# A change to a kernel

A Trainium2 kernel in Tile. Each change is traced through the code before it is run; then its result is given, and at the end why.

## The inputs

From the reference program:

~~~python
D_MODEL = 1024
BATCH = 1
SEQ = 512
DEPTH = 1
PLE_DIM = 256
MLA_HEADS = 8
MLA_NOPE_DIM = 64
MLA_ROPE_DIM = 32
MLA_V_DIM = 64
Q_LORA_RANK = 384
KV_LORA_RANK = 256
SB_HEADS = 8
SB_HEAD_DIM = 64
MLA_WIDTH = MLA_HEADS * MLA_V_DIM
SB_WIDTH = SB_HEADS * SB_HEAD_DIM
MIX_WIDTH = MLA_WIDTH + SB_WIDTH
IN_SPLITS = (Q_LORA_RANK,
             Q_LORA_RANK + KV_LORA_RANK,
             Q_LORA_RANK + KV_LORA_RANK + MLA_ROPE_DIM,
             Q_LORA_RANK + KV_LORA_RANK + MLA_ROPE_DIM + SB_WIDTH,
             Q_LORA_RANK + KV_LORA_RANK + MLA_ROPE_DIM + 2 * SB_WIDTH)
IN_COLS = Q_LORA_RANK + KV_LORA_RANK + MLA_ROPE_DIM + 3 * SB_WIDTH
ROPE_THETA = 10000.0
Q_BLOCK = 128
N_EXPERTS = 32
TOP_K = 4
D_FF = 1024
SWIGLU_LIMIT = 7.0
SWIGLU_ALPHA = 1.702
EXPERT_BLOCK = 128
RMS_EPS = 1e-6
MAX_POS_OFFSET = 4096
kernel_name = "hybrid_mla_stickbreak_moe_ple"
_drawn_inputs = setup_inputs
def setup_inputs(seed: int = 0) -> dict:
    key = jax.random.key(seed)
    ks = jax.random.split(key, 24)
    def nrm(k, shape, scale):
        return jax.random.normal(k, shape, jnp.float32) * scale
    def gain(k, shape):
        return 1.0 + 0.05 * jax.random.normal(k, shape, jnp.float32)
    offsets = jax.random.randint(ks[2], (BATCH, 1), 0, MAX_POS_OFFSET, dtype=jnp.int32)
    positions = offsets + jnp.arange(SEQ, dtype=jnp.int32)[None, :]
    return {
        'x': nrm(ks[0], (BATCH, SEQ, D_MODEL), 1.0),
        'p': nrm(ks[1], (DEPTH, BATCH, SEQ, PLE_DIM), 1.0),
        'positions': positions,
        'w_in': nrm(ks[3], (DEPTH, D_MODEL, IN_COLS), D_MODEL ** -0.5),
        'g_attn': gain(ks[4], (DEPTH, D_MODEL)),
        'g_cq': gain(ks[5], (DEPTH, Q_LORA_RANK)),
        'w_uq': nrm(ks[6], (DEPTH, Q_LORA_RANK, MLA_HEADS * (MLA_NOPE_DIM + MLA_ROPE_DIM)), Q_LORA_RANK ** -0.5),
        'g_ckv': gain(ks[7], (DEPTH, KV_LORA_RANK)),
        'w_ukv': nrm(ks[8], (DEPTH, KV_LORA_RANK, MLA_HEADS * (MLA_NOPE_DIM + MLA_V_DIM)), KV_LORA_RANK ** -0.5),
        'g_out_mla': gain(ks[9], (DEPTH, MLA_WIDTH)),
        'g_out_sb': gain(ks[10], (DEPTH, SB_WIDTH)),
        'w_o': nrm(ks[11], (DEPTH, MIX_WIDTH, D_MODEL), MIX_WIDTH ** -0.5),
        'g_moe': gain(ks[12], (DEPTH, D_MODEL)),
        'w_router': nrm(ks[13], (DEPTH, D_MODEL, N_EXPERTS), D_MODEL ** -0.5),
        'b_router': nrm(ks[14], (DEPTH, N_EXPERTS), 0.01),
        'w_gu': nrm(ks[15], (DEPTH, N_EXPERTS, D_MODEL, 2 * D_FF), D_MODEL ** -0.5),
        'b_gu': nrm(ks[16], (DEPTH, N_EXPERTS, 2 * D_FF), 0.01),
        'w_dn': nrm(ks[17], (DEPTH, N_EXPERTS, D_FF, D_MODEL), D_FF ** -0.5),
        'b_dn': nrm(ks[18], (DEPTH, N_EXPERTS, D_MODEL), 0.01),
        'g_ple': gain(ks[19], (DEPTH, D_MODEL)),
        'w_ple_gate': nrm(ks[20], (DEPTH, D_MODEL, D_MODEL), D_MODEL ** -0.5),
        'w_ple_proj': nrm(ks[21], (DEPTH, PLE_DIM, D_MODEL), PLE_DIM ** -0.5),
        'g_final': gain(ks[22], (D_MODEL,)),
    }
def setup_inputs(seed=0):
    import zlib
    import numpy as np
    out = dict(_drawn_inputs(seed))
    spreads = {}
    factors = {'b_router': 2.859, 'b_gu': 8.0, 'b_dn': 8.0, 'g_ple': 8.0}
    for name, (base, spread) in spreads.items():
        noise = np.random.default_rng([zlib.crc32(name.encode()), seed]).standard_normal(out[name].shape)
        drawn = base * np.exp(spread * noise) if base else spread * noise
        out[name] = __import__('jax').numpy.asarray(drawn.astype(out[name].dtype))
    for name, factor in factors.items():
        out[name] = (out[name] * factor).astype(out[name].dtype)
    return out
~~~

## The kernel

This version passes the check below. Parts that the changes do not touch are left out, as marked.

~~~python
import math
from contextlib import ExitStack
import concourse.bass as bass
import concourse.tile as tile
from concourse import mybir
from concourse.bass import ds
from concourse._compat import with_exitstack
F32 = mybir.dt.float32
F16 = mybir.dt.float16
BF16 = mybir.dt.bfloat16
I32 = mybir.dt.int32
U32 = mybir.dt.uint32
# ... lines 13 to 16 left out
P = 128
D = 1024
SEQ = 512
NT = SEQ // P
KD = D // P
NE = 32
# ... lines 23 to 28 left out
CAPS = [128, 128] + [128] * 4 + [112] * 2 + [96] * 4 + [80] * 6 + [72] * 2 + [64] * 12
MAXBLK = 48
SHIFT = 1200
RUNS = [0, 1]
for _i in range(15):
    RUNS += [2 + _i, 31 - _i]
@with_exitstack
def hybrid_layer(ctx: ExitStack, tc: tile.TileContext, x, p, positions, w_in, g_attn, g_cq, w_uq, g_ckv,
                 w_ukv, g_out_mla, g_out_sb, w_o, g_moe, w_router, b_router, w_gu, b_gu, w_dn, b_dn,
                 g_ple, w_ple_gate, w_ple_proj, g_final, out):
    nc = tc.nc
    V, A, G, PE, SY = nc.vector, nc.scalar, nc.gpsimd, nc.tensor, nc.sync
    def bc(ap, n):
        return ap.to_broadcast(n)
    x, out = x[0], out[0]
    p = p[0, 0]
    w_in, w_uq, w_ukv, w_o = w_in[0], w_uq[0], w_ukv[0], w_o[0]
    w_gu, b_gu, w_dn, b_dn = w_gu[0], b_gu[0], w_dn[0], b_dn[0]
    cst = ctx.enter_context(tc.tile_pool(name="cst", bufs=1))
# ... lines 48 to 57 stand in the diff
    pm = att.enter_context(tc.tile_pool(name="pm", bufs=2, space=PSUM, reuse_waits="tile"))
    def tmp32():
        return ap_.tile([P, 512], F32, name="t32", tag="t32", bufs=6)
    def load(name, ap, kk, n, eng=None, pool=None):
        r = (pool or rawp).tile([P, 4096], F32, name="raw", tag="raw")
        v = r[:, :kk * n].rearrange("p (k n) -> p k n", k=kk)
        if ap is not None:
            (eng or SY).dma_start(v, ap)
        return v
    def split_pieces(v, n):
        t = hlp.tile([P, 2, 4096], F16, name="whl", tag="raw")
        hv, lv = (t[:, q].rearrange("p (k n) -> p k n", k=v.shape[1]) for q in range(2))
        w = v.shape[2] // n
        for m in range(n):
            q = slice(m * w, (m + 1) * w)
# ... lines 73 to 75 left out
    def split(v, scales=None, pool=None):
        kk, n = v.shape[1], v.shape[2]
        t = (pool or hlp).tile([P, 2, 4096], F16, name="whl", tag="raw")
        hv, lv = (t[:, q, :kk * n].rearrange("p (k n) -> p k n", k=kk) for q in range(2))
        if scales is None:
            for k in range(0, kk, -(-kk // 2)):
                q = slice(k, min(kk, k + -(-kk // 2)))
                A.activation(hv[:, q], v[:, q], AF.Copy, scale=SW)
                V.scalar_tensor_tensor(lv[:, q], v[:, q], SW, hv[:, q], op0=OP.mult, op1=OP.subtract)
        else:
            for k in range(kk):
                A.activation(hv[:, k], v[:, k], AF.Copy, scale=scales[:, k:k + 1])
                V.scalar_tensor_tensor(lv[:, k], v[:, k], scales[:, k:k + 1], hv[:, k], op0=OP.mult,
                                       op1=OP.subtract)
        return hv, lv
    def kview(ap):
        return ap.rearrange("(k p) f -> p k f", p=P)
    acc = cst.tile([P, NT, D], F32, name="acc")
    xv = x.rearrange("(i p) d -> p i d", p=P)
    for i in range(NT):
        SY.dma_start(acc[:, i], xv[:, i])
    wiv = kview(w_in)
    r_qs = load("qs", None, KD, 512)
    for m in range(4):
        SY.dma_start(r_qs[:, :, m * P:(m + 1) * P], wiv[:, :, 672 + m * P:672 + (m + 1) * P])
    posi = ap_.tile([NT, 2 * P], I32, name="posi", tag="t16h", bufs=T16)[:, :P]
    A.dma_start(posi, positions[0].rearrange("(i p) -> i p", p=P))
    t_ = tmp32()
    rows, jp, posr = t_[:48, :P], t_[:, P:2 * P], t_[:NT, 2 * P:3 * P]
    r0 = 0
    gcol = {}
    for name, g in (("attn", g_attn), ("cq", g_cq), ("ckv", g_ckv), ("om", g_out_mla), ("os", g_out_sb),
                    ("moe", g_moe), ("ple", g_ple)):
# ... lines 109 to 117 left out
    identb = ap_.tile([P, P], BF16, name="identb")
    V.tensor_copy(identb, identf)
    cmask = ap_.tile([P, P], BF16, name="cmask")
    V.tensor_scalar(cmask, jp, 0.0, NEG, op0=OP.is_gt, op1=OP.mult)
    smask = ap_.tile([P, P], BF16, name="smask")
    V.tensor_scalar(smask, jp, 0.0, NEG, op0=OP.is_le, op1=OP.mult)
    ntri = ap_.tile([P, P], F16, name="ntri")
# ... lines 125 to 129 left out
    before = cst.tile([P, P], F16, name="before")
    V.tensor_scalar(before, jp, 0.0, None, op0=OP.is_gt)
    slots = cst.tile([P, P], F16, name="slots")
    G.iota(slots, pattern=[[1, P]], base=-SHIFT, channel_multiplier=0, allow_small_or_imprecise_dtypes=True)
# ... lines 134 to 139 left out
    freq = ap_.tile([P, 16], F32, name="freq")
# ... lines 141 to 144 left out
    def rstd_of(ss, n, mul=1.0, name="rs"):
        w = ss.shape[1]
        r = small.tile([P, w], F32, name=name, bufs=4)
# ... lines 148 to 175 left out
    post = small.tile([P, NT], F32, name="post")
    V.tensor_copy(post, pps[:, :NT])
    t_ = tmp32()
    ang, nrd = (t_[:, q * 64:(q + 1) * 64].rearrange("p (i f) -> p i f", i=NT) for q in range(2))
# ... lines 180 to 190 left out
    sin_t = ap_.tile([P, NT, 16], F32, name="sin_t")
# ... lines 192 to 194 left out
    cos_t = ap_.tile([P, NT, 16], F32, name="cos_t")
    sin_i = A.activation(cos_t, ang, AF.Sin)
    junk = cst.tile([P, D], BF16, name="junk")
    epsc = cst.tile([P, 1], F32, name="epsc")
    V.memset(epsc, EPS)
    xs2 = [s8p.tile([P, 2, D], F32, name="xs", tag="s8") for _ in range(2)]
    xs = [xs2[i // 2][:, i % 2] for i in range(NT)]
    for i in range(NT):
        ss = small.tile([P, 1], F32, name="ss", bufs=4)
        A.activation(junk, acc[:, i], AF.Square, accum_out=ss)
        sq_ = A.activation(ss, ss, AF.Sqrt, scale=1.0 / D, bias=epsc)
        r = small.tile([P, 1], F32, name="rx", bufs=4)
        V.reciprocal(r, ss)
        V.tensor_scalar(xs[i], acc[:, i], r, None, op0=OP.mult)
    pl_ = A.preload_act_table_set("natural_log_exp_and_others")
# ... lines 210 to 217 stand in the diff
            PE.transpose(ps[:, i * P:(i + 1) * P], xs[i][:, k * P:(k + 1) * P], identf)
        hl(uTh[:, k], uTl[:, k], ps, gc("attn")[:, k:k + 1])
    sqh = s8p.tile([P, 8, SEQ], F16, name="sqh", tag="s8")
    sql = s8p.tile([P, 8, SEQ], F16, name="sql", tag="s8")
    def sb_unit(w, off, m, scale):
        ps = mmp()
        for k in range(KD):
            mm3(ps, w[0][:, k, m * P:(m + 1) * P], w[1][:, k, m * P:(m + 1) * P], uTh[:, k], uTl[:, k],
                k == 0, k == KD - 1)
        hl(sqh[:, off + m], sql[:, off + m], ps, scale / S)
    def tok_proj(ps, ah, al, w, c0, c1):
        kk = w[0].shape[1]
        for k in range(kk):
# ... lines 231 to 252 stand in the diff
        V.tensor_scalar(cs[:, :n], cs[:, :n], r, None, op0=OP.mult)
        if nr:
            V.tensor_scalar(kr[:, i], ps[:, n:n + nr], 1.0 / S, None, op0=OP.mult)
            rope(kr[:, i:i + 1], i, 1)
        def rest():
            tp = ptp()
            for k in range(n // P):
                PE.transpose(tp[:, k * P:(k + 1) * P], cs[:, k * P:(k + 1) * P], identf)
            hl(tk(th, i), tk(tl, i), tp[:, :n].rearrange("p (k t) -> p k t", t=P), SX)
        return rest
    def rope(x12, i, h):
        cb = cos_t[:, i:i + 1].to_broadcast([P, h, 16])
        sb = sin_t[:, i:i + 1].to_broadcast([P, h, 16])
        t = small.tile([P, 2, 8, 16], F32, name="rt")
        x1, x2 = x12[:, :, :16], x12[:, :, 16:]
        t1, t2 = t[:, 0, :h], t[:, 1, :h]
        V.tensor_tensor(t1, x2, sb, op=OP.mult)
        V.tensor_tensor(t2, x1, sb, op=OP.mult)
        V.tensor_tensor(x1, x1, cb, op=OP.mult)
        V.tensor_tensor(x2, x2, cb, op=OP.mult)
        V.tensor_tensor(x1, x1, t1, op=OP.subtract)
        V.tensor_tensor(x2, x2, t2, op=OP.add)
    wrt = ap_.tile([P, KD, NE], F32, name="wrt")
    SY.dma_start(wrt, kview(w_router[0]))
    brt = ap_.tile([P, NE], F32, name="brt")
    SY.dma_start(brt, b_router.to_broadcast([P, NE]))
    rmoe = ap_.tile([P, NT], F32, name="rmoe")
    M16 = rm.tile([P, NT, NE], F16, name="M16")
# ... lines 281 to 287 stand in the diff
    st256 = rm.tile([64, 2], F16, name="st256")
    def router_w():
        V.tensor_scalar(erow, slotf[:96, :NE].rearrange("p (o e) -> p o e", o=1).to_broadcast([96, 3, NE]), -1.0, 31.0,
                        op0=OP.mult, op1=OP.add)
        V.tensor_scalar(erow[:, :, 0:1], erow[:, :, 0:1], 200000.0, None, op0=OP.add)
        V.tensor_scalar(erow[:, :, 1:2], erow[:, :, 1:2], 100000.0, None, op0=OP.add)
        t96 = tmp32()[:96, :96]
        V.tensor_tensor(t96, erow.rearrange("p a e -> p (a e)"), identf[:96, :96], op=OP.mult)
        V.tensor_reduce(ecol, t96, axis=AX.X, op=OP.add)
        V.memset(permbd, 0.0)
        V.tensor_tensor(st256, identf[:64, 0:2], identf[:64, 32:34], op=OP.add)
        V.tensor_scalar(st256, st256, SW, None, op0=OP.mult)
        V.tensor_tensor(wrt, wrt, gc("moe").rearrange("p (k o) -> p k o", o=1).to_broadcast([P, KD, NE]), op=OP.mult)
        V.tensor_scalar(brt, brt, SX, None, op0=OP.mult)
    def bias_l():
        later["bgr"] = load("bgu", None, 1, 2 * D)[:, 0]
        for q in range(2):
            SY.dma_start(later["bgr"][q * 32:(q + 1) * 32], b_gu)
    def bias_w():
        b = later["bgr"]
        for c in range(0, 2 * D, 512):
            t = ap_.tile([P, 512], F16, name="bth", tag="t16h", bufs=T16)[32:64]
            A.activation(btab[0:32, c:c + 512], b[0:32, c:c + 512], AF.Copy, scale=SX)
            A.activation(t, b[32:64, c:c + 512], AF.Copy, scale=SX)
            V.scalar_tensor_tensor(btab[32:64, c:c + 512], b[32:64, c:c + 512], SX, t, op0=OP.mult, op1=OP.subtract)
    wq = {}
    vmh = ap_.tile([P, NT, 512], F16, name="vmh")
    vml = ap_.tile([P, NT, 512], F16, name="vml")
    kT = {}
    def head_transposes(t, th, tl):
        for g in range(2):
            ps = ptp()
            for h in range(4):
                PE.transpose(ps[:96, h * P:(h + 1) * P], t[:, g * 4 + h], identf)
            hl(th[:, g * 4:(g + 1) * 4], tl[:, g * 4:(g + 1) * 4],
# ... lines 323 to 330 stand in the diff
            ps = mmp()
            tok_proj(ps, tk(ckh, i), tk(ckl, i), wq["kv"], hg * 512, (hg + 1) * 512)
            v = ps.rearrange("p (h c) -> p h c", h=4)
            A.activation(t[:, hg * 4:(hg + 1) * 4, :64], v[:, :, :64], AF.Copy, scale=1.0 / S)
            vh = vmh[:, i, hg * 256:(hg + 1) * 256].rearrange("p (h c) -> p h c", h=4)
# ... lines 336 to 342 stand in the diff
            ps = mmp()
            tok_proj(ps[:, :384], tk(cqh, i), tk(cql, i), wq["q"], hg * 384, (hg + 1) * 384)
            A.activation(t[:, hg * 4:(hg + 1) * 4], ps[:, :384].rearrange("p (h c) -> p h c", h=4), AF.Copy,
                         scale=1.0 / S)
        rope(t[:, :, 64:], i, 8)
        later["q", i] = lambda: head_transposes(t, tk(qT[0][:96], i), tk(qT[1][:96], i))
    def tmp16():
        return (ap_.tile([P, 512], F16, name="t16h", tag="t16h", bufs=T16),
                ap_.tile([P, 512], F16, name="t16l", tag="t16l", bufs=T16))
    def sb_stages(i, hs, o):
        w = len(hs) * (i + 1) * P
        q_ = slice(i * P, (i + 1) * P)
        st = {}
        def blk(t, n, j):
# ... lines 357 to 381 left out
        def sums():
            for n in range(len(hs)):
                for j in range(i + 1):
                    for jj in range(j, i + 1):
                        for s_ in st["s"]:
                            PE.matmul(blk(st["z"], n, j), ntri if jj == j else nones, blk(s_, n, jj), start=False,
# ... lines 388 to 395 left out
        def pv():
            ah, al = st["a"]
            for n, h in enumerate(hs):
                for j in range(i + 1):
                    mm3(o()[:, h], blk(ah, n, j), blk(al, n, j), vsh[:, j, h * 64:(h + 1) * 64],
                        vsl[:, j, h * 64:(h + 1) * 64], j == 0, j == i)
        return scores, soft, sums, probs, pv
    mla_scale = 96 ** -0.5
    def mla_stages(i, hs, o, rsum):
# ... lines 405 to 407 left out
        def scores():
            qh, ql = (tk(t_, i) for t_ in qT)
            ps = pz.tile([P, 512], F32, name="s", tag="s")
            for m, h in enumerate(hs):
                r = ps[:, m * n:(m + 1) * n]
                mm3(r, qh[:96, h], ql[:96, h], kT[0][:96, h, :n], kT[1][:96, h, :n], True, False)
                PE.matmul(r[:, n - P:], identb, cmask, start=False, stop=True, skip_group_check=True)
            st["s"] = ps
        def soft():
            ps = st["s"]
            mx = small.tile([P, 4], F32, name="mx", bufs=4)
# ... lines 419 to 429 left out
        def parts():
# ... lines 431 to 439 left out
        return scores, soft, transposes, parts, pv
# ... lines 441 to 446 left out
    dense = []
    def fill(ns):
        while dense and ns > 0:
            c, f = dense.pop(0)
# ... lines 451 to 457 left out
    def rsum_of(i):
        if i not in rs_t:
            rs_t[i] = small.tile([P, 8], F32, name="rsum", bufs=3)
        return rs_t[i]
    def group_out(i, g):
        ps = acco.pop((i, g))
        o = ap_.tile([P, 512], F32, name="o", tag="qkt", bufs=2)
        if g == 0:
            rsum = rs_t.pop(i)
            rr = small.tile([P, 8], F32, name="rr")
            V.tensor_scalar(rsum, rsum, 1024.0 * SX, None, op0=OP.mult)
            V.reciprocal(rr, rsum)
            V.tensor_tensor(o.rearrange("p (h d) -> p h d", h=8), ps,
                            rr.rearrange("p (h o) -> p h o", o=1).to_broadcast([P, 8, 64]), op=OP.mult)
        else:
            A.activation(o, ps.rearrange("p h d -> p (h d)"), AF.Copy, scale=1.0 / (1024.0 * SX))
        ss = small.tile([P, 1], F32, name="sso", bufs=4)
# ... lines 475 to 477 left out
        def rest():
            if i not in mT:
                mT[i] = (ap_.tile([P, KD, P], F16, name="mTh", tag="m2", bufs=2),
                         ap_.tile([P, KD, P], F16, name="mTl", tag="m2", bufs=2))
# ... lines 482 to 492 left out
    def route_a(i):
        ss = small.tile([P, 1], F32, name="ssm", bufs=4)
        A.activation(junk, acc[:, i], AF.Square, accum_out=ss)
        G.tensor_scalar(rmoe[:, i:i + 1], ss, 1.0 / D, EPS, op0=OP.mult, op1=OP.add)
        G.tensor_tensor(rmoe[:, i:i + 1], rmoe[:, i:i + 1], mhalf[:, :1], op=OP.pow)
        hT = []
        for q in range(2):
# ... lines 500 to 504 left out
                V.tensor_copy(t, tp)
            else:
                A.activation(t, tp, AF.Copy)
            hT.append(t)
        later["h", i] = hT
    def route_b(i):
        hT = later.pop(("h", i))
        ps = mmp()
        for k in range(KD):
            PE.matmul(ps[:, :NE], hT[k // 4][:, (k % 4) * P:(k % 4 + 1) * P], wrt[:, k], start=k == 0, stop=k == KD - 1)
        lg = small.tile([P, NE], F32, name="lg")
        V.scalar_tensor_tensor(lg, ps[:, :NE], rmoe[:, i:i + 1], brt, op0=OP.mult, op1=OP.add)
        t8 = small.tile([P, 8], F32, name="t8v")
        i8 = small.tile([P, 8], U32, name="i8v")
        V.max(t8, lg)
        V.max_index(i8, t8, lg)
        idf = small.tile([P, 4], F32, name="idf")
        V.tensor_copy(idf, i8[:, :4])
        eq = small.tile([P, 4, NE], F32, name="eq", bufs=1)
        V.tensor_tensor(eq, slotf[:, :NE].rearrange("p (o e) -> p o e", o=1).to_broadcast([P, 4, NE]),
                        idf.rearrange("p (k o) -> p k o", o=1).to_broadcast([P, 4, NE]), op=OP.is_equal)
        with nc.allow_low_precision(reason="zeros and one 1"):
            V.tensor_reduce(M16[:, i], eq.rearrange("p k e -> p e k"), axis=AX.X, op=OP.add)
        for ii in range(NT - 1, i - 1, -1):
            PE.matmul(ps[:, NE:2 * NE], before if ii == i else onesm, M16[:, ii], start=ii == NT - 1, stop=ii == i)
        V.scalar_tensor_tensor(posf[:, i], M16[:, i], -float(SHIFT), ps[:, NE:2 * NE], op0=OP.mult, op1=OP.add)
        def gates():
            nmx = small.tile([P, 1], F32, name="nmx")
            V.tensor_scalar(nmx, t8[:, 0:1], -1.0 / SX, None, op0=OP.mult)
            ex = small.tile([P, NE], F32, name="ex")
            A.activation(ex, lg, AF.Exp, scale=1.0 / SX, bias=nmx)
            V.tensor_tensor(ex, ex, M16[:, i], op=OP.mult)
            gs = small.tile([P, 1], F32, name="gs")
            V.tensor_reduce(gs, ex, axis=AX.X, op=OP.add)
            V.reciprocal(gs, gs)
            V.tensor_scalar(gs, gs, SX, None, op0=OP.mult)
            hl(X3[:, i, 0], X3[:, i, 1], ex, gs)
        return gates
    def u_parts(i, q):
        c = slice(q * 512, (q + 1) * 512)
        un = tmp32()
        V.scalar_tensor_tensor(un, acc[:, i, c], rmoe[:, i:i + 1], gmb[:, c], op0=OP.mult, op1=OP.mult)
        hl(uhl[0][:, i, c], uhl[1][:, i, c], un, SX)
    def run_units(us, ns):
        n = len(us)
        for k in range(n + 2):
            now = us[k] if k < n else []
            prev = us[k - 1] if 0 < k <= n else []
            old = us[k - 2] if k >= 2 else []
            for u in prev:
                u[2]()
            for u in now:
                u[0]()
            for u in prev:
                u[3]()
            for u in now:
                u[1]()
# ... lines 562 to 567 stand in the diff
        else:
            gu = w_gu[ds(reg, 1)].rearrange("o d f -> (o d) f")
            dn = w_dn[ds(reg, 1)].rearrange("o d f -> (o d) f")
        gv, dv = kview(gu), kview(dn)
        r = []
        for q in (0, 2, 1, 3):
            r.append(lambda pool=None, q=q: load("gu", gv[:, :, q * 512:(q + 1) * 512], KD, 512, pool=pool))
        for q in range(2):
            r.append(lambda pool=None, q=q: load("dn", dv[:, q * 4:(q + 1) * 4], 4, D, pool=pool))
        return r
    loaders = {}
    wpv = kview(w_ple_gate[0])
    loaders["t"] = [lambda pool: load("pj", kview(w_ple_proj[0]), 2, D, pool=pool),
                    lambda pool: load("g0", wpv[:, :, :512], KD, 512, pool=pool),
                    lambda pool: load("g1", wpv[:, :, 512:], KD, 512, pool=pool)]
    def load_chunk(s_, q):
        if s_ not in loaders:
            reg = s_ if s_ < 2 else SY.value_load(order[0:1, s_:s_ + 1], min_val=0, max_val=NE - 1)
            loaders[s_] = chunk_loads(reg)
        return loaders[s_][q](pool=raw2 if nld % 4 >= 2 else rawp)
    jobs = [(s_, q) for s_ in RUNS for q in range(6)] + [("t", q) for q in range(3)]
    raws, parts = {}, {}
# ... lines 590 to 601 stand in the diff
        sb_unit(w_qs, 0, m, 0.5)
    w_ks = split(r_ks)
    r_vs = load("vs", wiv[:, :, 1696:2208], KD, 512)
    for m in range(4):
        sb_unit(w_ks, 4, m, 0.25)
    w_vs = split(r_vs)
    r_cq = load("cq", wiv[:, :, 0:384], KD, 384)
    for i in range(NT):
# ... lines 610 to 616 stand in the diff
        later["w"] = split(r_ckv)
        later["r_uq"] = load("uq", kview(w_uq), 3, 768)
    def uq_w():
        wq["kv"] = split(later["r_ukv"], gc("ckv", gw))
        wq["q"] = split(later["r_uq"], gc("cq", gw))
    def ukv_l():
        later["r_ukv"] = load("ukv", kview(w_ukv), 2, 1024)
    for i in range(NT):
        dense.append((3900, lambda i=i: c_first(i, w_cq, 384, 0, cqh, cql)))
        if i == 1:
            dense.append((0, ckv_w))
        if i:
            dense.append((200, lambda i=i: later[i - 1, 384]()))
    dense.append((0, ukv_l))
    for i in range(NT):
        dense.append((2900, lambda i=i: c_first(i, later["w"], 256, 32, ckh, ckl)))
        dense.append((200, (lambda i=i: later[i - 1, 256]()) if i else (lambda: later[3, 384]())))
        if i == 0:
            dense.append((0, uq_w))
    dense.append((200, lambda: later[3, 256]()))
    for i in range(NT):
        dense.append((2600, lambda i=i: kv_unit(i)))
        dense.append((400, lambda i=i: later["k", i]()))
    dense.append((2900, lambda: q_unit(3)))
    dense.append((400, lambda: later["q", 3]()))
    def sb_units(i):
        return [sb_stages(i, hs, lambda: acc_o(i, 1)) for hs in units(i)]
    def mla_units(i):
        return [mla_stages(i, hs, lambda: acc_o(i, 0), lambda: rsum_of(i)) for hs in units(i)]
    def zipped(a, b):
        n = max(len(a), len(b))
        r = []
        for k in range(n):
            r.append(a[k * len(a) // n:(k + 1) * len(a) // n] + b[k * len(b) // n:(k + 1) * len(b) // n])
        return r
    def wo_split(n):
        wq["o", n] = split(later["r_wo", n], gw[:, gcol["om"][0]:gcol["om"][0] + 8])
    run_units([[u] for u in sb_units(3)], 6200)
# ... lines 655 to 660 stand in the diff
    dense.append((0, lambda: wo_load(1)))
    for i in (2, 1, 0):
        dense.append((2900, lambda i=i: q_unit(i)))
        dense.append((400, lambda i=i: later["q", i]()))
    dense.append((0, router_w))
    rest = [group_out(3, 1)]
    run_units(zipped(mla_units(3), sb_units(2)), 1300)
    fill(1e9)
    def route(i):
        later["g", i] = route_b(i)
    for i in (3, 2, 1, 0):
        rest.append(group_out(i, 0))
        if i == 3:
            dense.append((0, lambda: wo_split(0)))
# ... lines 675 to 686 stand in the diff
            dense.append((5200, lambda i=i, n=n: wo_unit(i, n)))
            if i == 0:
                dense.append((0, lambda n=n: u_parts(1, n)))
        dense.append((1700, lambda i=i: route_a(i)))
        dense.append((1000, lambda i=i: route(i)))
        if i:
            dense.append((0, lambda i=i: later["g", i]()))
            rest = [group_out(i - 1, 1)]
            us = zipped(mla_units(i - 1), sb_units(i - 2) if i > 1 else [])
            run_units(us, 11000 / (len(us) + 2))
    fill(1e9)
    for q in range(2):
        u_parts(0, q)
# ... lines 700 to 707 stand in the diff
    pg_ = moe.enter_context(tc.tile_pool(name="pg", bufs=2, space=PSUM, reuse_waits="tile"))
    uh, ul = uhl
    issue(RUN)
    def pg(name="pg"):
        return pg_.tile([P, 512], F32, name=name, tag="pg")
    slots2 = mk.tile([P, P], F16, name="slots2")
    G.iota(slots2.rearrange("p (a s) -> p a s", a=2), pattern=[[0, 2], [1, 64]], base=-SHIFT, channel_multiplier=0,
           allow_small_or_imprecise_dtypes=True)
    XT = mk.tile([96, NT, P], F16, name="XT")
    XS = mk.tile([P, NT, 3, NE], F16, name="XS")
    XP = mk.tile([P, NT, NE], F32, name="XP")
    perm256 = mk.tile([64, NE], F16, name="perm256")
    perm1 = mk.tile([96, NE], F16, name="perm1")
    eid = mk.tile([NE, 2], F16, name="eid")
    srt = mk.tile([P, 2, NE], F32, name="srt")
    def sort_rank():
        M3 = mk.tile([P, NT, 3, NE], F16, name="M3")
        V.tensor_copy(M3, M16.rearrange("p i (o e) -> p i o e", o=1).to_broadcast([P, NT, 3, NE]))
# ... lines 726 to 738 left out
        rank = mk.tile([96, 1], F32, name="rank")
        V.tensor_scalar(gtm, krow, kcol, None, op0=OP.is_gt)
        V.tensor_reduce(rank, gtm, axis=AX.X, op=OP.add)
        V.tensor_scalar(perm1, slotf[:96, :NE], rank, None, op0=OP.is_equal)
        V.tensor_scalar(perm256, slotf[:64, :NE], rank[:64], SW, op0=OP.is_equal, op1=OP.mult)
        for a in range(3):
            V.tensor_copy(permbd[a * 32:(a + 1) * 32, a], perm1[a * 32:(a + 1) * 32])
        V.tensor_copy(X3[:, :, 2], posf)
    def sort_cols():
        xps = pg_.tile([P, 1024], F16, name="xps", tag="pg")
        for i in range(NT):
            PE.transpose(xps[:96, i * P:(i + 1) * P], X3[:, i].rearrange("p a e -> p (a e)"), ident)
        V.tensor_copy(XT.rearrange("q i t -> q (i t)"), xps[:96, :SEQ])
        sps = pg()
# ... lines 753 to 758 stand in the diff
        for i in range(NT):
            PE.matmul(xs_ps[:, i * 96:(i + 1) * 96], XT[:, i], permbd.rearrange("q a s -> q (a s)"), start=True,
                      stop=True)
        V.tensor_copy(XS.rearrange("p i a s -> p (i a s)"), xs_ps[:, :NT * 96])
        V.tensor_copy(XP, xs_ps[:, :NT * 96].rearrange("p (i a s) -> p i a s", i=NT, a=3)[:, :, 2])
    tot = mk.tile([1, 1], I32, name="tot")
    binfo = mk.tile([P, 3], F32, name="binfo")
    bstart = mk.tile([P, MAXBLK], F32, name="bstart")
    bint = mk.tile([1, 2, MAXBLK], I32, name="bint")
    def over_blocks():
        caps = mk.tile([P, NE], F32, name="caps")
        s0 = 0
        while s0 < NE:
            s1 = s0
            while s1 < NE and CAPS[s1] == CAPS[s0]:
                s1 += 1
            G.memset(caps[:, s0:s1], float(CAPS[s0]))
# ... lines 776 to 803 left out
    def over_rows():
        bps = pg()
        for a in range(3):
            PE.transpose(bps[:, a * P:(a + 1) * P], binfo[:, a:a + 1].to_broadcast([P, P]), identf)
# ... lines 808 to 811 left out
    for n in range(2):
        for q in range(2):
            SY.dma_start(bdr[n][q * 32:(q + 1) * 32], b_dn[:, n * 512:(n + 1) * 512])
    bdh, bdl = (mp.tile([P, D], F16, name="bd", tag="yl", bufs=4)[:64] for _ in range(2))
# ... lines 816 to 818 left out
    def bias_down(tiles):
        for i in tiles:
            for n in range(2):
                ps = pg()
                for q, b_ in enumerate((bdh, bdl)):
                    PE.matmul(ps, XT[:64, i], b_[:, n * 512:(n + 1) * 512], start=q == 0, stop=q == 1)
                V.scalar_tensor_tensor(acc[:, i, n * 512:(n + 1) * 512], ps, 1.0 / S,
                                       acc[:, i, n * 512:(n + 1) * 512], op0=OP.mult, op1=OP.add)
# ... lines 827 to 832 left out
    def gather(oh, gate, c, dup, parts=True):
        cc = 2 * c if dup else c
        if parts:
            xT = mp.tile([P, 2, KD, P], F16, name="xT", tag="xT", bufs=2)
        else:
            xT = mp.tile([P, KD, P], F32, name="xTf", tag="xT", bufs=2)
        for n in range(2 if parts else 1):
            us = (uhl[n],) if parts else uhl
            for q in range(2):
# ... lines 842 to 847 left out
                A.activation((xT[:, n] if parts else xT)[:, q * 4:(q + 1) * 4, :c],
                             ps[:, :4 * c].rearrange("p (k c) -> p k c", k=4), AF.Copy, scale=1.0 if parts else SW)
# ... lines 850 to 859 left out
        ohT = mp.tile([P, SEQ], F16, name="ohT", bufs=4)
        A.activation(ohT[:cc], tp[:cc, :SEQ], AF.Copy)
        return xT, gcl, ohT
    def up_half(wg, wl_, xT, brow, j, c):
        hs = []
        for off, get in ((0, wg), (D, wl_)):
            w = get()
            ps = ph_.tile([P, 512], F32, name="hps", tag="ph")
            for m in range(4):
                o = ps[:, m * c:(m + 1) * c]
                col = off + j * 512 + m * P
                PE.matmul(o, btab[:, col:col + P], brow.to_broadcast([64, c]), start=True, stop=False)
                f = slice(m * P, (m + 1) * P)
                for k in range(KD):
                    if not isinstance(w, tuple):
                        PE.matmul(o, w[:, k, f], xT[:, k, :c], start=False, stop=k == KD - 1)
# ... lines 876 to 879 left out
                    PE.matmul(o, wlo, xT[:, 0, k, :c], start=False, stop=k == KD - 1)
            hs.append(ps[:, :4 * c])
# ... lines 882 to 900 left out
    def down(y, act, raw, w, j, c, last):
        for m in range(4):
            for n in range(2):
                first, end = j == 0 and m == 0, last and m == 3
                cols = slice(n * 512, (n + 1) * 512)
                if w is None:
                    PE.matmul(y[n][:c], act[:, m], raw[:, m, cols], start=first, stop=end, skip_group_check=True)
# ... lines 908 to 915 left out
    def y_out(y, gcl, c):
        yh = mp.tile([P, D], F16, name="yh", tag="yh", bufs=4)
        yl = mp.tile([P, D], F16, name="yl", tag="yl", bufs=4)
        for n in range(2):
            s_ = slice(n * 512, (n + 1) * 512)
            A.activation(yh[:c, s_], y[n][:c], AF.Copy, scale=gcl[:c])
            V.scalar_tensor_tensor(yl[:c, s_], y[n][:c], gcl[:c], yh[:c, s_], op0=OP.mult, op1=OP.subtract)
        return yh, yl
    def combine(group):
        for i in range(NT):
            for n in range(2):
                ps = pg()
                last = len(group) - 1
                for e, (yh, yl, ohT, c) in enumerate(group):
# ... lines 930 to 934 left out
    def overflow():
        nover = nc.values_load(tot[0:1, 0:1], min_val=0, max_val=MAXBLK)
        with tc.For_i(0, nover, 1) as b:
            lds = chunk_loads(SY.value_load(bint[0:1, 1, ds(b, 1)], min_val=0, max_val=NE - 1))
            rp = V.value_load(bint[0:1, 0, ds(b, 1)], min_val=0, max_val=NE - 1)
            xc = mp.tile([P, NT, 1], F32, name="xc")
            V.tensor_copy(xc, XP[:, :, ds(rp, 1)])
            st = mp.tile([P, 1], F32, name="st")
            V.tensor_copy(st, bstart[:, ds(b, 1)])
            V.tensor_scalar(xc, xc, st, None, op0=OP.subtract)
            gt = mp.tile([P, NT, 2], F16, name="gt")
            for q in range(2):
                V.tensor_copy(gt[:, :, q:q + 1], XS[:, :, q, ds(rp, 1)])
            br = mp.tile([64, 1], F16, name="br")
            V.tensor_copy(br, perm256[:, ds(rp, 1)])
            xT, gcl, ohT = gather(onehots(lambda i: xc[:, i], P, False), lambda i: gt[:, i], P, False, parts=False)
            acts = [up_half(lambda: lds[2 * j](pool=hl2), lambda: lds[2 * j + 1](pool=hl2), xT, br, j, P)
                    for j in range(2)]
            y = [py_.tile([P, 512], F32, name="y", tag="py") for _ in range(2)]
# ... lines 954 to 974 stand in the diff
        oh = onehots(lambda i: pos[:, i, s_:s_ + 1], c, c <= 64)
        if between is not None:
            between()
        X_ = X3 if s_ < 2 else XS
        return gather(oh, lambda i: X_[:, i, 0:2, s_], c, c <= 64)
    def at(ns_, k):
        for f in extra.pop((ns_, k), ()):
# ... lines 982 to 990 stand in the diff
        cc = 2 * c if c <= 64 else c
        xT, gcl, ohT = nxt
        brow = st256[:, s_:s_ + 1] if s_ < 2 else perm256[:, s_:s_ + 1]
        acts = []
        for j in range(2):
            acts.append(up_half(lambda: take(s_, 2 * j), lambda: take(s_, 2 * j + 1), xT, brow, j, c))
            at(ns_, j + 1)
        if ns_ + 1 < NE:
            nxt = prep(RUNS[ns_ + 1])
        y = [py_.tile([P, 512], F32, name="y", tag="py") for _ in range(2)]
        for j in range(2):
            w = take(s_, 4 + j)
            raw = raws.pop((s_, 4 + j))
            down(y, acts[j] if w is None else act_split(acts[j], c), raw, w, j, c, j == 1)
        at(ns_, 3)
        group.append(y_out(y, gcl, cc) + (ohT, cc))
        if len(group) == 2:
            combine(group)
            group = []
        at(ns_, 4)
        at(ns_ + 1, 0)
    assert not extra
    moe.close()
    tp_ = ctx.enter_context(tc.tile_pool(name="tail", bufs=1, reuse_waits="tile"))
    pt_ = ctx.enter_context(tc.tile_pool(name="pt", bufs=4, space=PSUM, reuse_waits="tile"))
    def tps_(name="tp"):
        return pt_.tile([P, 512], F32, name=name, tag="tp")
    pin = tp_.tile([P, NT, 256], F32, name="pin")
    A.dma_start(pin, p.rearrange("(i p) d -> p i d", p=P))
    gfb = tp_.tile([P, D], F32, name="gfb")
    A.dma_start(gfb, g_final.rearrange("(o d) -> o d", o=1).to_broadcast([P, D]))
    pTh = tp_.tile([P, 2, SEQ], F16, name="pTh")
    pTl = tp_.tile([P, 2, SEQ], F16, name="pTl")
    for k in range(2):
        ps = tps_()
        for i in range(NT):
            PE.transpose(ps[:, i * P:(i + 1) * P], pin[:, i, k * P:(k + 1) * P], identf)
        hl(pTh[:, k], pTl[:, k], ps, SX)
    wp = take("t", 0)
    pp_ = tp_.tile([P, NT, D], F32, name="pp")
# ... lines 1031 to 1035 left out
    w_g = [take("t", 1), take("t", 2)]
    hs_ = tp_.tile([P, NT, D], F32, name="hs")
    for i in range(NT):
        ss = small.tile([P, 1], F32, name="ss", bufs=4)
        A.activation(junk, acc[:, i], AF.Square, accum_out=ss)
        r = rstd_of(ss, D)
        V.tensor_scalar(hs_[:, i], acc[:, i], r, None, op0=OP.mult)
    gTh = s8p.tile([P, KD, SEQ], F16, name="gTh", tag="s8")
    gTl = s8p.tile([P, KD, SEQ], F16, name="gTl", tag="s8")
    for k in range(KD):
# ... lines 1046 to 1050 left out
    for i in range(NT):
# ... lines 1052 to 1058 left out
        ss = small.tile([P, 1], F32, name="ssf", bufs=4)
        A.activation(junk, acc[:, i], AF.Square, accum_out=ss)
        r = rstd_of(ss, D)
        V.scalar_tensor_tensor(acc[:, i], acc[:, i], r, gfb, op0=OP.mult, op1=OP.mult)
        SY.dma_start(ov[:, i], acc[:, i])
_INS = ['x', 'p', 'positions', 'w_in', 'g_attn', 'g_cq', 'w_uq', 'g_ckv', 'w_ukv', 'g_out_mla', 'g_out_sb', 'w_o',
        'g_moe', 'w_router', 'b_router', 'w_gu', 'b_gu', 'w_dn', 'b_dn', 'g_ple', 'w_ple_gate', 'w_ple_proj',
        'g_final']
_OUTS = [((1, 512, 1024), 'float32')]
def kernel(**inputs):
# ... lines 1069 to 1075 left out
    for name in _INS:
        a = _np.ascontiguousarray(inputs[name])
        arrays[f"in_{name}_dram"] = a
        args.append(nc.dram_tensor(f"in_{name}_dram", a.shape, _mybir.dt.from_np(a.dtype), kind="ExternalInput").ap())
    for i, (shape, dtype) in enumerate(_OUTS):
        dt = _mybir.dt.from_np(_np.dtype(dtype))
        args.append(nc.dram_tensor(f"out_{i}_dram", shape, dt, kind="ExternalOutput").ap())
# ... lines 1083 to 1087 left out
~~~

## The check

Each version is built for the chip and then run in the instruction-level simulator with its race detector on. The run must end, and the outputs must be finite and agree with the reference within bounds. A version can fail by a data race, a semaphore race, a deadlock, NaN or inf, wrong values, a read of memory that it has not written, or a refusal by the build. The simulator fills memory that was never written with NaN and refuses most reads of bytes that still belong to an earlier tile. Tile gives a tile its slot at its first write; tiles of one tag take their slots in the order in which the code first writes them, while other ready work may be reordered; a deadlock over slots is found when the kernel is built.

## Change 1, to the kernel above

~~~diff
--- before.py
+++ after.py
@@ -48,10 +48,12 @@
     rawp = ctx.enter_context(tc.tile_pool(name="rawp", bufs=2))
     hlp = ctx.enter_context(tc.tile_pool(name="hlp", bufs=2))
     small = ctx.enter_context(tc.tile_pool(name="small", bufs=2))
+    raw2 = ctx.enter_context(tc.tile_pool(name="raw2", bufs=2, reuse_waits="tile"))
+    hl2 = ctx.enter_context(tc.tile_pool(name="hl2", bufs=1, reuse_waits="tile"))
     s8p = ctx.enter_context(tc.tile_pool(name="s8p", bufs=2, reuse_waits="tile"))
     rm = ctx.enter_context(tc.tile_pool(name="rm", bufs=1, reuse_waits="tile"))
     att = ExitStack()
-    T16 = 6
+    T16 = 5
     ap_ = att.enter_context(tc.tile_pool(name="att", bufs=1, reuse_waits="tile"))
     po = att.enter_context(tc.tile_pool(name="po", bufs=2, space=PSUM, reuse_waits="tile"))
     pz = att.enter_context(tc.tile_pool(name="pz", bufs=2, space=PSUM, reuse_waits="tile"))
@@ -210,8 +212,8 @@
     for dep in (sq_, sin_i):
         tc.add_manual_dep(pl_.ins, dep.ins.name, mybir.DependencyInfo(mybir.DependencyClass.NoSync,
                           mybir.DependencyReason.DATA), reason="table order")
-    uTh = ap_.tile([P, KD, SEQ], F16, name="uTh", tag="t8", bufs=2)
-    uTl = ap_.tile([P, KD, SEQ], F16, name="uTl", tag="t8", bufs=2)
+    t_ = raw2.tile([P, 2, KD, SEQ], F16, name="uT", tag="raw")
+    uTh, uTl = t_[:, 0], t_[:, 1]
     for k in range(KD):
         ps = mmp("xtp")
         for i in range(NT):
@@ -231,22 +233,23 @@
             mm3(ps, ah[:, k], al[:, k], w[0][:, k, c0:c1], w[1][:, k, c0:c1], k == 0, k == kk - 1)
     def tk(t, i):
         return t[:, :, i * P:(i + 1) * P]
-    vsh = ap_.tile([P, NT, 512], F16, name="vsh", tag="vs", bufs=2)
-    vsl = ap_.tile([P, NT, 512], F16, name="vsl", tag="vs", bufs=2)
+    t_ = raw2.tile([P, 16, 512], F16, name="vscq", tag="raw")
+    vsh, vsl, cqh, cql = t_[:, :4], t_[:, 4:8], t_[:, 8:11], t_[:, 11:14]
     def vs_unit(i, w):
         ps = mmp()
         tok_proj(ps, tk(uTh, i), tk(uTl, i), w, 0, 512)
         hl(vsh[:, i], vsl[:, i], ps, SX / S)
-    cqh = ap_.tile([P, 3, SEQ], F16, name="cqh")
-    cql = ap_.tile([P, 3, SEQ], F16, name="cql")
     ckh = ap_.tile([P, 2, SEQ], F16, name="ckh", tag="m2", bufs=2)
     ckl = ap_.tile([P, 2, SEQ], F16, name="ckl", tag="m2", bufs=2)
     kr = ap_.tile([P, NT, 32], F32, name="kr")
+    cs3 = ap_.tile([P, 3, 384], F32, name="cs", tag="cs")
+    ncs = [0]
     def c_unit(i, w, n, nr, th, tl):
         ps = mmp()
         tok_proj(ps[:, :n + nr], tk(uTh, i), tk(uTl, i), w, 0, n + nr)
         ss = small.tile([P, 1], F32, name="ssc", bufs=4)
-        cs = ap_.tile([P, 384], F32, name="cs", tag="cs", bufs=3)
+        cs = cs3[:, ncs[0] % 3]
+        ncs[0] += 1
         A.activation(cs[:, :n], ps[:, :n], AF.Copy, scale=1.0 / S)
         A.activation(junk[:, :n], ps[:, :n], AF.Square, scale=1.0 / S, accum_out=ss)
         r = rstd_of(ss, n)
@@ -281,7 +284,7 @@
     posf = rm.tile([P, NT, NE], F32, name="posm")
     X3 = rm.tile([P, NT, 3, NE], F16, name="X3")
     btab = rm.tile([64, 2 * D], F16, name="btab")
-    uhl, gmb = [], None
+    uhl = []
     erow = rm.tile([96, 3, NE], F32, name="erow")
     ecol = rm.tile([96, 1], F32, name="ecol")
     permbd = rm.tile([96, 3, NE], F16, name="permbd")
@@ -323,8 +326,8 @@
                ps[:96].rearrange("p (h t) -> p h t", h=4), SX)
     def kv_unit(i):
         if i == 0:
-            kT[0] = ap_.tile([P, 8, SEQ], F16, name="kTh", tag="t8", bufs=2)
-            kT[1] = ap_.tile([P, 8, SEQ], F16, name="kTl", tag="t8", bufs=2)
+            t_ = raw2.tile([P, 2, 8, SEQ], F16, name="kT", tag="raw")
+            kT[0], kT[1] = t_[:, 0], t_[:, 1]
         t = ap_.tile([P, 8, 96], F32, name="kt", tag="qkt", bufs=2)
         V.tensor_copy(t[:, :, 64:], kr[:, i:i + 1].to_broadcast([P, 8, 32]))
         for hg in range(2):
@@ -336,7 +339,8 @@
             vl = vml[:, i, hg * 256:(hg + 1) * 256].rearrange("p (h c) -> p h c", h=4)
             hl(vh, vl, v[:, :, 64:], SX / S)
         later["k", i] = lambda: head_transposes(t, tk(kT[0][:96], i), tk(kT[1][:96], i))
-    qT = [ap_.tile([P, 8, SEQ], F16, name=n_) for n_ in ("qTh", "qTl")]
+    t_ = hl2.tile([P, 2, 8, SEQ], F16, name="qT", tag="raw")
+    qT = [t_[:, 0], t_[:, 1]]
     def q_unit(i):
         t = ap_.tile([P, 8, 96], F32, name="qt", tag="qkt", bufs=2)
         for hg in range(2):
@@ -562,6 +566,7 @@
             fill(ns)
             for u in old:
                 u[4]()
+    later = {}
     def chunk_loads(reg):
         if isinstance(reg, int):
             gu, dn = w_gu[reg], w_dn[reg]
@@ -590,12 +595,26 @@
     nld, nsp, nhl = 0, 0, 0
     RUN, AHEAD = 4, 2
     order = rm.tile([1, NE], I32, name="order")
-    raw2 = None
     def issue(upto):
         nonlocal nld
-        while nld < min(upto, len(jobs)):
+        while nld < min(upto, len(jobs)) and (jobs[nld][0] in (0, 1) or "order" in later):
             raws[jobs[nld]] = load_chunk(*jobs[nld])
             nld += 1
+    NATIVE = [c < 128 for c in CAPS]
+    def advance(upto):
+        nonlocal nsp, nhl
+        while nsp <= min(upto, len(jobs) - 1):
+            issue(nsp + RUN)
+            j = jobs[nsp]
+            if j[1] == 5 and NATIVE[j[0]]:
+                parts[j] = None
+            else:
+                parts[j] = split(raws[j], pool=hlp if nhl % 3 else hl2)
+                nhl += 1
+            nsp += 1
+    def take(s_, q):
+        advance(jobs.index((s_, q)) + AHEAD)
+        return parts.pop((s_, q))
     w_qs = split_pieces(r_qs, 4)
     r_ks = load("ks", wiv[:, :, 1184:1696], KD, 512)
     for m in range(4):
@@ -610,7 +629,6 @@
         vs_unit(i, w_vs)
     w_cq = split(r_cq)
     r_ckv = load("ckv", wiv[:, :, 384:672], KD, 288)
-    later = {}
     def c_first(i, w, n, nr, th, tl):
         later[i, n] = c_unit(i, w, n, nr, th, tl)
     def ckv_w():
@@ -655,6 +673,8 @@
     fill(1e9)
     def wo_load(n):
         later["r_wo", n] = load("wo%d" % n, kview(w_o)[:, :, n * 512:(n + 1) * 512], KD, 512)
+    gmb = ap_.tile([P, 1152], F32, name="gmb", tag="cs")
+    SY.dma_start(gmb[:, :D], g_moe[0:1].to_broadcast([P, D]))
     bias_l()
     wo_load(0)
     dense.append((0, bias_w))
@@ -675,12 +695,13 @@
             dense.append((0, lambda: wo_split(1)))
             dense.append((0, lambda: issue(2)))
         if i == 1:
-            gmb = ap_.tile([P, D], F32, name="gmb", tag="vs", bufs=2)
-            SY.dma_start(gmb, g_moe[0:1].to_broadcast([P, D]))
+            dense.append((0, lambda: issue(3)))
             uhl += [s8p.tile([P, NT, D], F16, name=n_, tag="s8") for n_ in ("uh", "ul")]
             for ii in (3, 2):
                 for q in range(2):
                     dense.append((300, lambda ii=ii, q=q: u_parts(ii, q)))
+        if i == 0:
+            dense.append((0, lambda: advance(0)))
         for f in rest:
             dense.append((250, f))
         for n in range(2):
@@ -700,8 +721,6 @@
     later["g", 0]()
     att.close()
     moe = ExitStack()
-    raw2 = ctx.enter_context(tc.tile_pool(name="raw2", bufs=2, reuse_waits="tile"))
-    hl2 = ctx.enter_context(tc.tile_pool(name="hl2", bufs=1, reuse_waits="tile"))
     mp = mk = moe.enter_context(tc.tile_pool(name="moe", bufs=1, reuse_waits="tile"))
     ph_ = moe.enter_context(tc.tile_pool(name="ph", bufs=4, space=PSUM, reuse_waits="tile"))
     py_ = moe.enter_context(tc.tile_pool(name="py", bufs=2, space=PSUM, reuse_waits="tile"))
@@ -753,6 +772,7 @@
         PE.matmul(sps[:, 0:NE], eid[:, 0:1].to_broadcast([NE, P]), perm1[:NE], start=True, stop=True)
         PE.matmul(sps[:, NE:2 * NE], eid[:, 1:2].to_broadcast([NE, P]), perm1[:NE], start=True, stop=True)
         V.tensor_copy(order, sps[0:1, :NE])
+        later["order"] = True
         V.tensor_copy(srt.rearrange("p a s -> p (a s)"), sps[:, :2 * NE])
     def sort_perm():
         xs_ps = pg()
@@ -954,21 +974,6 @@
             for j in range(2):
                 down(y, acts[j], lds[4 + j](pool=hl2), None, j, P, j == 1)
             combine([y_out(y, gcl, P) + (ohT, P)])
-    NATIVE = [c < 128 for c in CAPS]
-    def advance(upto):
-        nonlocal nsp, nhl
-        while nsp <= min(upto, len(jobs) - 1):
-            issue(nsp + RUN)
-            j = jobs[nsp]
-            if j[1] == 5 and NATIVE[j[0]]:
-                parts[j] = None
-            else:
-                parts[j] = split(raws[j], pool=hl2 if nhl % 3 == 2 else hlp)
-                nhl += 1
-            nsp += 1
-    def take(s_, q):
-        advance(jobs.index((s_, q)) + AHEAD)
-        return parts.pop((s_, q))
     def prep(s_, between=None):
         c = CAPS[s_]
         pos = posf if s_ < 2 else XP
@@ -982,9 +987,9 @@
             f()
     extra = {(0, 0): [sort_rank], (0, 1): [sort_cols], (0, 2): [sort_perm, bias_parts],
              (0, 3): [over_blocks], (1, 0): [over_rows, lambda: bias_down((0, 1))], (1, 1): [lambda: bias_down((2, 3))],
-             (1, 4): [overflow]}
+             (3, 4): [overflow]}
     group = []
-    nxt = prep(0, lambda: advance(0))
+    nxt = prep(0, lambda: advance(1))
     at(0, 0)
     for ns_, s_ in enumerate(RUNS):
         c = CAPS[s_]
~~~

### Trace

1. The hunks in order.
 - Pools: `raw2` (2 slots) and `hl2` (1 slot) open before `att`; T16 goes 6 to 5.
 - `uTh/uTl` become halves of one `raw2` tile.
 - `vsh, vsl, cqh, cql` become slices of a second `raw2` tile; `cs` becomes `cs3[:, ncs[0] % 3]`.
 - `gmb` is dropped from the `uhl` line.
 - `kT` moves to `raw2`, `qT` to `hl2`.
 - `later = {}` moves up; its later copy goes.
 - `issue` gains an order gate; `advance`/`take` move up, and `hl2` now serves `nhl % 3 == 0` instead of 2.
 - `gmb` takes tag `cs` and is loaded earlier.
 - `issue(3)` and `advance(0)` join `dense`.
 - The old pool lines go; `later["order"] = True` is added.
 - `overflow` moves from (1, 4) to (3, 4), and the first `prep` calls `advance(1)`.

2. Space. Added in the attention phase: 2 x 16 KiB for `raw2` and 16 KiB for `hl2`, 48 KiB. Removed: `t8` 16, `vs` 8, `cqh/cql` 6, `qT` 16, one t16h slot 1, together 47 KiB. `cs` was 3 x 1536 = 4608 B; `cs3` is 3 x 384 x 4 = 4608 B, and `gmb` at 1152 x 4 = 4608 B fits the same slot. Growth is 1 KiB; the full total cannot be formed from the printed lines. The expert phase holds the same pools as before.

3. Slices of the shared tile. `t_[:, :4]`, `[:, 4:8]`, `[:, 8:11]`, `[:, 11:14]` of 16 rows of 512 give 4, 4, 3, 3 rows, disjoint and in range. Each keeps the partition in dim 0. Rows 14 and 15 are unwritten and no printed line reads them.

4. Does `raw2` turn over safely in attention? First writes: `uT`, then `vscq` in `vs_unit`, then `kT` in `later["k", 0]`. The third needs `uT` released. Its readers are `sb_unit`, `vs_unit` and `c_unit`; every `c_first` stands before `kv_unit` in `dense`, and `dense.pop(0)` keeps that order. Job 2 is the fourth tile (`nld % 4 >= 2`), issued by `issue(3)` at i == 1. The last `vsh` reads are in `sb_units(0)`, run in the i == 2 trip by `us = zipped(mla_units(i - 1), sb_units(i - 2) ...)`; the last `cq` read is in `q_unit(0)`, drained by `fill(1e9)`. Job 3 needs `kT` free; it is issued by `advance(0)` at i == 0, after `run_units` of `mla_units(0)`. This closes.

5. Does `hl2` turn over safely there? `qT` is written by `later["q", 3]` first and last read by scores of `mla_units(0)`. At i == 0 `advance(0)` splits job 0 with nhl = 0, and `hlp if nhl % 3 else hl2` picks `hl2`. That follows the last `qT` read, while `hlp` still holds the two `wo` splits. The changed residue serves this, and the place closes.

6. `cs3` and `gmb`. Trips 0, 1, 2, 3 use rows 0, 1, 2, 0. The `rest` of trip 0 is queued right after `c_first(1)`, ahead of trip 3; in the ckv series the running counter stays within the same distance of three. The `gmb` DMA is written after a `fill(1e9)` that drains `later[3, 256]`, so all readers of `cs3` are known. `u_parts` reads `gmb` later. Closes.

7. Order gate. Job 12 is the first needing `order`; it needs `nsp + 4 > 12`, nsp = 9, reached in `take(1, 1)` at index 7. `sort_cols` sets the flag at (0, 1), in the first trip, after `V.tensor_copy(order, ...)`. So the register load follows the write. Closes. `later` exists before any printed call that uses it.

8. Normal split rotation. While part k is used, jobs up to k + 2 are split, at most three parts live, for three slots. Job 3 (nhl 3) takes `hl2` in `take(0, 3)`'s look-ahead, or earlier in `take(0, 1)`, `advance(3)`, by which time part 0's matmuls have been written. Native jobs only thin the window. Closes.

9. Is `hl2` free when `overflow` runs? Its body calls `lds[2 * j](pool=hl2)`, `lds[2 * j + 1](pool=hl2)` and `lds[4 + j](pool=hl2)`. `load` and `split` both use tag "raw", so these loads compete with split parts for the single `hl2` slot. A part that has been split before the loop but is read after it would hold that slot.

10. The previous placement as a count. At (1, 4), `take(1, 5)` is index 11 and advances to 13. Slots 0 and 1 of `RUNS` have cap 128, so nothing is skipped: jobs 12 and 13 have nhl 12 and 13, residues 0 and 1. The old rule used `hl2` for residue 2, so both were in `hlp` and `hl2` was free.

11. The new placement. `RUNS` begins 0, 1, 2, 31, 3, 30. Trip ns_ = 3 is s_ = 31, jobs 18 to 23. `CAPS[2]` is 128 (`[128, 128] + [128] * 4`), so job 17 is split; `CAPS[31]` is 64, so job 23 sets `parts[j] = None`. Splits up to job 23: 6 + 6 + 6 + 5 = 23, nhl values 0 to 22. `take(31, 5)` is index 23 and runs `advance(25)`:
 - job 24 = (3, 0): nhl = 23, 23 % 3 = 2, `hlp`;
 - job 25 = (3, 1): nhl = 24, 24 % 3 = 0, `hl2`.
 Nhl becomes 25.

12. Who reads job 25? `take(3, 1)` inside `up_half` of trip ns_ = 4. `at(ns_, 4)` with ns_ = 3 comes before that trip. In code order: split of job 25 writes the `hl2` tile; the `For_i` body writes new `hl2` tiles; then the matmuls read part 25. The first load in the loop needs the slot, the slot is released only after those matmuls, and those matmuls stand after the loop. Can the first write of job 25 be pushed behind the loop? No: tiles of one tag get their first write in code order, and its write comes first. Can the reads move ahead of the loop? The matmuls that read part 25 write into a PSUM tile of tag `ph`, and `up_half` in the loop body first writes tiles of that tag earlier in code order, so the later reads cannot be finished before the loop. The cycle does not depend on the runtime value `nover`, since slots are assigned at build.

13. Remaining places. `prep(0, lambda: advance(1))` splits job 1 into `hlp` with the `wo` parts already read, and issues job 4 into the `rawp` slot that job 0 left after its split. `issue(RUN)` finds nld = 4 and does nothing. Neither adds a fault.

14. Weighing. The attention-phase reuse of `raw2`, `hl2` and `cs` closes. The count in step 11 leaves a live part in the one-slot `hl2` across the overflow loop, on every schedule and for all inputs. The forecast is a deadlock over slots, found when the kernel is built. The remaining doubt is in left-out lines only.

Verdict before the run: it deadlocks (chance of passing: 6 in 100).

### Result

The version deadlocked.

~~~text
DeadlockException: Deadlock detected!
Tile whl_7194 (needed by I-7195, InstActivation from kernel.py::85) is waiting for a slot of tag 'raw' of pool 'hlp' (bufs=2); all of that tag's slots are held by whl_6606, whl_7077.
Tile raw_6843 (needed by I-6713, BassTileLoopBlock from kernel.py::957) is waiting for a slot of tag 'raw' (without tag= or offset=, a tile's tag is its name) of pool 'hl2' (bufs=1); all of that tag's slots are held by whl_6632.
If the tiles on a line above must be live at the same time, raise bufs= for their tag or give some of them another tag.
  line 1088, in kernel: with _tile.TileContext(nc) as tc:
~~~

## Trying a fix

Steps 11 and 12 found this. `raw_6843` is the loop's load in `hl2`, and its holder `whl_6632` is likely part 25. `whl_7194` waits in `hlp` behind that block, probably for part 24. Line `(3, 4): [overflow]` must move to a combined boundary with `hl2` free.

~~~diff
--- before.py
+++ after.py
@@ -988,5 +988,5 @@
     extra = {(0, 0): [sort_rank], (0, 1): [sort_cols], (0, 2): [sort_perm, bias_parts],
              (0, 3): [over_blocks], (1, 0): [over_rows, lambda: bias_down((0, 1))], (1, 1): [lambda: bias_down((2, 3))],
-             (3, 4): [overflow]}
+             (5, 4): [overflow]}
     group = []
     nxt = prep(0, lambda: advance(1))
~~~

Through trip 5, jobs 23 and 35 are native, so 34 of 36 jobs are split. `take(30, 5)` advances to 37; jobs 36 and 37 get nhl 34 and 35, residues 1 and 2, both `hlp`. The last `hl2` part, job 34, is read by `down` before the loop. Trip 5 also ends with an empty `group`. Space does not change; the risk left is the attention phase's extra 1 KiB, or a data fault that the build failure hid. Chance of passing: 86 in 100.

The patched version passed the check.

The pass confirms that (5, 4) clears the slot deadlock. The attention-phase reuse stands in the passing version, though no run tested a hunk of it alone, and nothing was run on a chip. The patch cures the fault and gives up only the overflow loop's earlier place. The move is one way and not the only one, as the "must" above would have it: the rule asks only that no part read after the loop hold `hl2` when the loop needs it. Correction to the forecast's "extra 1 KiB": `T16` also sizes `t16l`, so 48 KiB go out for 48 in.

## Why change 1 failed

The rule is the message's: a tile waits until a holder of its tag's slot is released. A part split before the overflow loop and read after it must therefore stay out of `hl2`, from which the loop loads. At (3, 4) the look-ahead has split jobs 24 and 25, and job 25 took the one `hl2` slot. It is the last tile put there before the loop, so it is the holder `whl_6632` in the message, and its readers stand after the loop that waits for its slot. Before change 1, overflow ran at (1, 4): jobs 12 and 13 had residues 0 and 1 while `hl2` took residue 2.

On a chip. The build stops while the instructions are being ordered, so no program exists and nothing reaches a chip.

The trace in hindsight. Steps 9, 11 and 12 decided it; the counts `nhl` 23 and 24 recompute correctly. Step 12 followed only the `hl2` wait; the message adds a wait on `hlp`. Step 2 is wrong that one t16h slot of 1 KiB is all that lowering `T16` removes: `T16` also sizes the tag `t16l` in `tmp16`, so 2 KiB go, 48 KiB are removed in all, and the printed growth is 0, not 1 KiB. The full space total rests on left-out lines. Step 6 is wrong that the rest of trip 0 "is queued right after `c_first(1)`": `dense.append((0, ckv_w))` stands between, and the row reuse still closes. Of the two places that step 8 offers for the split of job 3, `take(0, 1)` is the one, since it already advances to 3. The patched version keeps the `raw2`, `hl2` and `cs` reuse of steps 3 to 6, so its pass supports those closings under the checker.

To carry over. When a change alters which pool a look-ahead split rotates into, or moves a loop that loads from one of those pools, recount the split counter at the loop's new place, native jobs skipped, and check that no part read after the loop holds the one slot the loop needs.
